# A change to a kernel

A Trainium2 kernel in Tile. Each change is traced through the code before it is run; then its result is given, and at the end why.

## The inputs

From the reference program:

~~~python
D_MODEL = 1024
BATCH = 1
SEQ = 512
DEPTH = 2
GRID_W = 64
CTX_LEN = 256
N_MIXERS = 4
EPS = 1e-6
F32 = jnp.float32
ML_HEADS = 4
ML_DK = 256
ML_DV = 512
ML_QK = ML_HEADS * ML_DK
ML_INNER = ML_HEADS * ML_DV
ML_CHUNK = 64
ML_SPLITS = (ML_QK, 2 * ML_QK, 2 * ML_QK + ML_INNER, 2 * ML_QK + 2 * ML_INNER, 2 * ML_QK + 3 * ML_INNER)
ML_PROJ = 2 * ML_QK + 3 * ML_INNER + 4 * ML_HEADS
AT_HEADS = 16
AT_KV_HEADS = 4
AT_GROUP = AT_HEADS // AT_KV_HEADS
AT_HEAD_DIM = 64
AT_WINDOW = 128
AT_BLOCK = 128
AT_Q = AT_HEADS * AT_HEAD_DIM
AT_KV = AT_KV_HEADS * AT_HEAD_DIM
AT_SPLITS = (AT_Q, AT_Q + AT_KV, AT_Q + 2 * AT_KV)
AT_PROJ = 2 * AT_Q + 2 * AT_KV
ROPE_BASE = 10000.0
SC_WIDTH = D_MODEL
SC_KSIZE = 3
SC_PROJ = 4 * SC_WIDTH
HG_EXPAND = 128
HG_HEADS = D_MODEL // HG_EXPAND
HG_FDIM = HG_HEADS * HG_EXPAND
HG_IDIM = D_MODEL
HG_HEAD_I = HG_IDIM // HG_HEADS
HG_CHUNK = 64
HG_SPLITS = (HG_FDIM, 2 * HG_FDIM, 3 * HG_FDIM, 3 * HG_FDIM + HG_IDIM)
def setup_inputs(seed: int = 0) -> dict:
    key = jax.random.key(seed)
    ks = iter(jax.random.split(key, 40))
    def nrm(shape, scale):
        return scale * jax.random.normal(next(ks), shape, F32)
    n_a, n_b, n_c, n_d = (_layers_of(m) for m in range(N_MIXERS))
    d = D_MODEL
    f_bias = jnp.linspace(3.0, 6.0, ML_HEADS, dtype=F32)
    ml_gate_b = jnp.stack([nrm((n_a, ML_HEADS), 0.1), f_bias + nrm((n_a, ML_HEADS), 0.1),
                           nrm((n_a, ML_HEADS), 0.1), f_bias + nrm((n_a, ML_HEADS), 0.1)], axis=1)
    return {
        'x': nrm((BATCH, SEQ, d), 1.0),
        'c': nrm((BATCH, d), 1.0),
        'ctx': nrm((BATCH, CTX_LEN, d), 1.0),
        'c_ctx': nrm((d,), 1.0),
        'ada_w': nrm((DEPTH, d, 3 * d), 0.5 * d ** -0.5),
        'ada_b': nrm((DEPTH, 3 * d), 0.02),
        'norm_g': 1.0 + nrm((DEPTH, d), 0.02),
        'ml_w_in': nrm((n_a, d, ML_PROJ), d ** -0.5),
        'ml_gate_b': ml_gate_b,
        'ml_head_g': 1.0 + nrm((n_a, ML_INNER), 0.02),
        'ml_w_out': nrm((n_a, ML_INNER, d), ML_INNER ** -0.5),
        'at_w_in': nrm((n_b, d, AT_PROJ), d ** -0.5),
        'at_q_g': 1.0 + nrm((n_b, AT_HEAD_DIM), 0.02),
        'at_k_g': 1.0 + nrm((n_b, AT_HEAD_DIM), 0.02),
        'at_sink': nrm((n_b, AT_HEADS), 1.0),
        'at_w_out': nrm((n_b, AT_Q, d), AT_Q ** -0.5),
        'sc_w_in': nrm((n_c, d, SC_PROJ), d ** -0.5),
        'sc_conv_w': nrm((n_c, SC_KSIZE, SC_WIDTH), SC_KSIZE ** -0.5),
        'sc_conv_b': nrm((n_c, SC_WIDTH), 0.02),
        'sc_w_out': nrm((n_c, SC_WIDTH, d), SC_WIDTH ** -0.5),
        'hg_w_in': nrm((n_d, d, HG_PROJ), d ** -0.5),
        'hg_f_b': nrm((n_d, 2, HG_FDIM), 0.1),
        'hg_lb': nrm((n_d, 2, DEPTH, HG_FDIM), 0.1),
        'hg_head_g': 1.0 + nrm((n_d, HG_IDIM), 0.02),
        'hg_w_out': nrm((n_d, HG_IDIM, d), HG_IDIM ** -0.5),
    }
def setup_inputs(seed=0):
    import zlib
    import numpy as np
    out = dict(_drawn_inputs(seed))
    spreads = {}
    factors = {'ada_b': 3.611,
     'norm_g': 8.0,
     'ml_head_g': 8.0,
     'at_q_g': 8.0,
     'at_k_g': 8.0,
     'at_sink': 8.0}
    for name, (base, spread) in spreads.items():
        noise = np.random.default_rng([zlib.crc32(name.encode()), seed]).standard_normal(out[name].shape)
        drawn = base * np.exp(spread * noise) if base else spread * noise
        out[name] = __import__('jax').numpy.asarray(drawn.astype(out[name].dtype))
    for name, factor in factors.items():
        out[name] = (out[name] * factor).astype(out[name].dtype)
    return out
~~~

## The kernel

This version passes the check below. Parts that the changes do not touch are left out, as marked.

~~~python
from contextlib import ExitStack
import concourse.bass as bass
import concourse.tile as tile
from concourse import mybir
from concourse.masks import make_identity
from concourse._compat import with_exitstack
F32 = mybir.dt.float32
F32R = mybir.dt.float32r
BF16 = mybir.dt.bfloat16
I32 = mybir.dt.int32
AF = mybir.ActivationFunctionType
ALU = mybir.AluOpType
AX = mybir.AxisListType
P = 128
D = 1024
KT = D // P
TL = 512
TC = 256
T = TL + TC
EPS = 1e-6
NH0 = 4
MAGIC = 196608.0
CLAMP = 30.0
NEG = -30000.0
BIG = -(2.0**100)
RS0 = 1.34 * 2.0**62
PASSES = ((0, 0), (0, 1), (1, 0))
@with_exitstack
def hybrid_kernel(ctx: ExitStack, tc: tile.TileContext, a: dict, out: bass.AP, dbg=None):
    nc = tc.nc
    ve, se, ge, te, sy = nc.vector, nc.scalar, nc.gpsimd, nc.tensor, nc.sync
    dbg = dbg or {}
    sb = ctx.enter_context(tc.tile_pool(name="sb", bufs=1))
    dr = ctx.enter_context(tc.tile_pool(name="dr", bufs=1, space=bass.MemoryType.DRAM))
    sb0 = tc.alloc_tile_pool(name="sb0", bufs=1, reuse_waits="tile")
    ps0 = tc.alloc_tile_pool(name="ps0", bufs=1, space=bass.MemoryType.PSUM, reuse_waits="tile")
    cnt = [0]
    def mk(pool, shape, dt, tag, bufs=1, name=None):
        cnt[0] += 1
        return pool.tile(shape, dt, tag=tag, bufs=bufs, name=f"{name or tag}{cnt[0]}")
    def t_(shape, dt, tag, bufs=1):
        return mk(sb, shape, dt, tag, bufs)
    def t0(shape, dt, tag, bufs=1):
        return mk(sb0, shape, dt, tag, bufs)
    def big(name):
        return mk(ps0, [P, 1024], F32, "big", 3, name)
    def ch(name):
        return mk(ps0, [P, 1024], F32, "ch", 1, name)
    def tmp(n=T, dt=F32):
        return t0([P, n], dt, "tmp", 5)
    def f32(ap):
        return ap.bitcast(F32)
    def copy(eng, dst, src):
        if eng is se:
            se.copy(dst, src)
        else:
            eng.tensor_copy(dst, src)
    def split(src, hi, lo, he=None, le=None):
        copy(he or se, hi, src)
        return (le or ve).tensor_sub(lo, src, f32(hi))
    def tri(dst, src, d, nb):
        sgn = 1 - 2 * d
        ge.affine_select(out=dst, in_=src, pattern=[[0, nb], [sgn, P]], compare_op=ALU.is_ge,
                         fill=NEG, base=0, channel_multiplier=-sgn)
# ... lines 65 to 72 left out
    def ada0(i):
        st = stage[i % 11]
        sy.dma_start(st, a["ada"][0, i // 2, :, 1 - i % 2])
        return st
# ... lines 77 to 81 left out
    def load_x():
        xs = [t_([P, 4, T], F32, n) for n in ("xa", "xb")]
        for j in range(KT):
            sy.dma_start(xs[j // 4][:, j % 4], a["xin"][:, j])
        return xs, [xs[j // 4][:, j % 4] for j in range(KT)]
# ... lines 87 to 109 left out
    modc = t_([P, 2, 3, KT, 2], F32, "modc")
    bp1 = t_([P, 2, KT], F32, "bp1")
    ve.tensor_scalar(bp1, adab[:, :, 1], 1.0, None, op0=ALU.add)
    def load_w(src, le=None, he=None, raw=None):
        if raw is None:
            raw = t_([P, 1024], F32, "wraw", 2)
        sy.dma_start(raw, src)
        hi = t_([P, 1024], F32R, "whi", 3)
        lo = t_([P, 1024], F32R, "wlo", 3)
        split(raw, hi, lo, he, le)
        return [w.rearrange("p (k c) -> p k c", k=4) for w in (hi, lo)]
    def load_unit(arr, le=None):
        return [load_w(arr[hf], le) for hf in range(2)]
    def after(*insts):
        st = ExitStack()
        for i in insts:
            st.enter_context(tc.issue_after(getattr(i, "ins", i)))
        return st
    def mm3(outs, w, ms, first, last):
        for i, (s, m) in enumerate(PASSES):
            for o, mv in zip(outs, ms):
                te.matmul(o, w[s], mv[m], start=first and i == 0, stop=last and i == 2)
    def rsqrt(dst, v, y, w, prev=None):
        if prev is not None:
            with after(prev):
                tbl = se.preload_act_table_set("natural_log_exp_and_others")
            with after(tbl):
                se.activation(y, v, AF.Ln)
        else:
            se.activation(y, v, AF.Ln)
        exp = se.activation(y, y, AF.Exp, scale=-0.5)
        ve.tensor_mul(w, y, y)
        ve.scalar_tensor_tensor(w, w, -0.5, v, ALU.mult, ALU.mult)
        return exp, ve.scalar_tensor_tensor(dst, w, 1.5, y, ALU.add, ALU.mult)
    def dots(layer, part, j, src, c2, vecs=(0, 1), pool=()):
        for v in vecs:
            if v in pool:
                ge.tensor_mul(src, src, c2[:, v])
                se.activation(src, src, AF.Copy, accum_out=modc[:, layer, part, j, v : v + 1])
                continue
            junk = t0([P, 1024], BF16, "junk", 1)
            ve.tensor_tensor_reduce(
                out=junk, in0=src, in1=c2[:, v], scale=1.0, scalar=0.0,
                op0=ALU.mult, op1=ALU.add, accum_out=modc[:, layer, part, j, v : v + 1])
    def mod_fix(layer, part, j, nv=2):
        m = modc[:, layer, part, j, 0:nv]
        if part == 1:
            ve.tensor_scalar(m, m, bp1[:, layer, j : j + 1], ng[:, layer, j : j + 1], op0=ALU.add, op1=ALU.mult)
        else:
            ve.tensor_scalar(m, m, adab[:, layer, part, j : j + 1], None, op0=ALU.add)
    HL = HC = None
    def hparts(k, lat=True, cx=True):
        r = []
        if lat:
            r.append((HL[:, 0, k], HL[:, 1, k]))
        if cx:
            r.append((HC[:, 0, k], HC[:, 1, k]))
        return r
# ... lines 168 to 186 left out
    HL = t_([P, 2, KT, TL], F32R, "HL")
    HC = t_([P, 2, KT, TC], F32R, "HC")
# ... lines 189 to 200 left out
    for j in range(KT):
# ... lines 202 to 211 left out
        mul = (ge if j else ve).tensor_mul(xr, x[j], rstd)
# ... lines 213 to 220 left out
        for u in range(2):
            w = wq[u][j // 4]
            for f in range(2):
                c = slice(f * P, (f + 1) * P)
                mm3([acc[u][:, f * TL : (f + 1) * TL]], (w[0][:, j % 4, c], w[1][:, j % 4, c]), hparts(j, cx=False), st, sp)
                for i, (wi, m) in enumerate(PASSES):
                    te.matmul(acc[2][:, u * TL + f * TC : u * TL + (f + 1) * TC], w[wi][:, j % 4, c], HC[:, m, j],
                              start=False, stop=sp and f == 1 and i == 2)
    qkp = t0([P, 6144], F32R, "qkp")
    qk = qkp.rearrange("p (m f t) -> p m f t", m=4, f=2)
    for u in range(2):
        for f in range(2):
            split(acc[2][:, u * TL + f * TC : u * TL + (f + 1) * TC], qk[:, 2 * u, f, TL:T], qk[:, 2 * u + 1, f, TL:T])
    for f in range(2):
        for u in range(2):
            evac = split(acc[u][:, f * TL : (f + 1) * TL], qk[:, 2 * u, f, 0:TL], qk[:, 2 * u + 1, f, 0:TL])
    negM_d = dr.tile([64, T], F32, name="negM_d")
    mexp_d = dr.tile([64, T], F32, name="mexp_d")
    gcol = t0([P, 6, 8], F32, "gcol")
    ebcol = t0([P, 6, 8], F32, "ebcol")
    def gates(pg):
# ... lines 242 to 245 left out
        se.activation(i_, pg[64:128, 0:T], AF.Identity, bias=gb[64:128])
        ve.tensor_scalar(t2, f, CLAMP, 0.0, op0=ALU.add, op1=ALU.min)
        ve.tensor_scalar(f, f, -CLAMP, None, op0=ALU.max)
        se.activation(f, f, AF.Exp, scale=-1.0)
        se.activation(f, f, AF.Ln, bias=1.0)
        ve.tensor_sub(f, t2, f)
        ve.tensor_scalar(t2, f, MAGIC, MAGIC, op0=ALU.add, op1=ALU.subtract)
        ve.tensor_sub(f, f, t2)
        def scan(dst, src, op):
            for r, (c0, l0) in ((slice(0, 32), (slice(TL, T), slice(0, TL))),
                                (slice(32, 64), (slice(T - 1, TL - 1, -1), slice(TL - 1, None, -1)))):
                ve.tensor_tensor_scan(dst[r, c0], src[r, c0], src[r, c0], 0.0, op0=op, op1=ALU.bypass)
                last = dst[r, T - 1 : T] if r.start == 0 else dst[r, TL : TL + 1]
                ve.tensor_tensor_scan(dst[r, l0], src[r, l0], src[r, l0], last, op0=op, op1=ALU.bypass)
        scan(t3, t2, ALU.add)
        scan(t2, f, ALU.add)
        fa, fb = t3, t2
        ve.tensor_scalar(f, i_, MAGIC, MAGIC, op0=ALU.add, op1=ALU.subtract)
        ve.tensor_sub(i_, i_, f)
        ve.tensor_sub(f, f, fa)
# ... lines 266 to 270 left out
        se.activation(fa, fa, AF.Exp, scale=-1.0)
        ve.tensor_scalar(t4, t4, -1.0, None, op0=ALU.mult)
        sy.dma_start(negM_d, t4)
        sy.dma_start(mexp_d, fa)
        for src, dst in ((f, gcol), (i_, ebcol)):
            pt = ch("pgt")
# ... lines 277 to 279 left out
            for d in range(2):
                gates.last = ve.tensor_copy(dst[:, :, 4 * d : 4 * d + 4], p3[:, :, 32 * d : 32 * d + 4])
    def proj_ft(unit, f, name):
        pb = big(name)
        for k in range(KT):
            hi, lo = unit[k // 4]
            c = slice(f * P, (f + 1) * P)
            mm3((pb[:, 0:TL], pb[:, TL:T]), (hi[:, k % 4, c], lo[:, k % 4, c]), hparts(k), k == 0, k == KT - 1)
        return pb
    def q_k(h):
        qkp = t0([P, 6144], F32R, "qkp")
        v = qkp.rearrange("p (m f t) -> p m f t", m=4, f=2)
        for u in range(2):
            unit = load_unit(a["w0"][h, u])
            for f in range(2):
                pb = proj_ft(unit, f, "pqk")
                split(pb[:, 0:T], v[:, 2 * u, f], v[:, 2 * u + 1, f])
        return qkp, v
    def scores(v):
        s = t0([P, 3584], F32, "s")
        for b in (4, 5, 0, 1, 2, 3):
            pb = big("psc")
            ks = slice(b * P, (b + 1) * P)
            for f in range(2):
                w = (v[:, 2, f, ks], v[:, 3, f, ks])
                lat, cx = [[(v[:, 0, f, l:r], v[:, 1, f, l:r])] for l, r in ((0, TL), (TL, T))]
                if b < 4:
                    mm3((pb[:, 0:TL],), w, lat, f == 0, f == 1)
                else:
                    mm3((pb[:, 0:TL], pb[:, TL:T]), w, lat + cx, f == 0, f == 1)
            o, n = (b * TL, TL) if b < 4 else (2048 + (b - 4) * T, T)
            scores.last = se.mul(s[:, o : o + n], pb[:, 0:n], 0.0625)
        return s
    def decay(h, s, qkp):
        nM, nD = [None, None], [None, None]
        pbt = t0([P, 1792], F32, "pb")
        S4, S5 = s[:, 2048 : 2048 + T], s[:, 2048 + T : 2048 + 2 * T]
        B4, B5 = pbt[:, 512:1152], pbt[:, 1152:1792]
        def col(t, b, d):
            return t[:, b, 4 * d + h : 4 * d + h + 1]
        def rows(d):
            nM[d] = t0([P, T], F32, f"bc{d}")
            sy.dma_start(nM[d], negM_d[32 * d + h : 32 * d + h + 1].partition_broadcast(P))
            sy.dma_start(rowt[32 * d : 32 * d + 1], mexp_d[32 * d + h : 32 * d + h + 1])
            nD[d] = tmp()
            tri(nD[d].rearrange("p (b t) -> p b t", t=P), nM[d].rearrange("p (b t) -> p b t", t=P), d, 6)
        def ebl(d, b, *ranges):
            e = tmp()
            l, r = b * P, (b + 1) * P
            se.activation(e[:, l:r], nD[d][:, l:r], AF.Exp, bias=col(gcol, b, d))
            for lo, hi in ranges:
                se.activation(e[:, lo:hi], nM[d][:, lo:hi], AF.Exp, bias=col(gcol, b, d))
            return e
        def mul(dst, e, d, b, s_ap):
            ve.scalar_tensor_tensor(dst, e, col(ebcol, b, d), s_ap, ALU.mult, ALU.mult)
        n = 0
        def den_split(acc):
            hl = [tmp(T, F32R), tmp(T, F32R)]
            split(acc, hl[0], hl[1])
            return hl
        def den_mm(d, hl):
            nonlocal n
            for i in range(2):
                for lo, hi in ((0, TL), (TL, T)):
                    te.matmul(pd[:, lo:hi], sel[d], hl[i][:, lo:hi], start=(n == 0), stop=(n == 3))
                n += 1
        rows(1)
        acc = tmp()
        e = ebl(1, 4, (0, TL))
        mul(B4, e[:, 0:640], 1, 4, S4[:, 0:640])
        e = ebl(1, 5, (0, 640))
        mul(B5[:, 0:TL], e[:, 0:TL], 1, 5, S5[:, 0:TL])
        mul(S5[:, TL:640], e[:, TL:640], 1, 5, S5[:, TL:640])
        mul(B5[:, TL:640], e[:, 640:T], 1, 5, S5[:, 640:T])
        ge.tensor_add(acc[:, 0:TL], B4[:, 0:TL], B5[:, 0:TL])
        ge.tensor_add(acc[:, TL:640], B4[:, TL:640], S5[:, TL:640])
        ge.tensor_copy(acc[:, 640:T], B5[:, TL:640])
        for b in range(4):
            sj = s[:, b * TL : (b + 1) * TL]
            l, r = b * P, (b + 1) * P
            e = ebl(1, b, *([(0, l)] if b else []))
            mul(pbt[:, l:r], e[:, l:r], 1, b, sj[:, l:r])
            if b:
                mul(sj[:, 0:l], e[:, 0:l], 1, b, sj[:, 0:l])
                ge.tensor_add(acc[:, 0:l], acc[:, 0:l], sj[:, 0:l])
        ge.tensor_add(acc[:, 0:TL], acc[:, 0:TL], pbt[:, 0:TL])
        hl = den_split(acc)
        yield
        pd = ch("pden")
        den_mm(1, hl)
        rows(0)
        acc = tmp()
        e = ebl(0, 4, (0, TL), (640, T))
        mul(S4, e, 0, 4, S4)
        e = ebl(0, 5, (0, TL))
        mul(S5[:, 0:TL], e[:, 0:TL], 0, 5, S5[:, 0:TL])
        mul(S5[:, 640:T], e[:, 640:T], 0, 5, S5[:, 640:T])
        ge.tensor_add(acc[:, 0:TL], S4[:, 0:TL], S5[:, 0:TL])
        ge.tensor_copy(acc[:, TL:640], S4[:, TL:640])
        ge.tensor_add(acc[:, 640:T], S4[:, 640:T], S5[:, 640:T])
        for b in range(4):
            sj = s[:, b * TL : (b + 1) * TL]
            l, r = b * P, (b + 1) * P
            e = ebl(0, b, *([(r, TL)] if b < 3 else []))
            mul(sj[:, l:TL], e[:, l:TL], 0, b, sj[:, l:TL])
            ge.tensor_add(acc[:, l:TL], acc[:, l:TL], sj[:, l:TL])
        hl = den_split(acc)
        yield
        den_mm(0, hl)
        den = tmp()[0:64]
# ... lines 390 to 418 left out
        for b in (4, 5, 0, 1, 2, 3):
            o, n = (b * TL, TL) if b < 4 else (2048 + (b - 4) * T, T)
            hi, lo = qkp[:, o : o + n], plo[b]
            split(s[:, o : o + n], hi, lo, se, ge if b in (4, 0, 2) else ve)
            pl[b] = (hi, lo)
        yield pl
    def v_proj(h, vv):
        for u in range(2):
            unit = load_unit(a["w0"][h, 2 + u], ge)
            for tp in range(3):
                pb = big("pv")
                pbv = pb.rearrange("p (b c) -> p b c", b=2)
                for b in range(2):
                    n = 2 * tp + b
                    for k in range(KT):
                        hk = [(HL[:, m, k, n * P : (n + 1) * P] if n < 4 else HC[:, m, k, (n - 4) * P : (n - 3) * P])
                              for m in range(2)]
                        w = unit[k // 4]
                        mm3((pbv[:, b, 0:256],), hk, [(w[0][:, k % 4], w[1][:, k % 4])], k == 0, k == KT - 1)
                split(pbv[:, :, 0:256], *[m[:, 2 * tp : 2 * tp + 2, u * 256 : (u + 1) * 256] for m in vv])
                yield
    def pv(vv, pl, s):
        H = s[:, 0 : 4 * T].rearrange("p (e t) -> p e t", e=4)
        ss = tmp()
        for e in range(4):
            pb = big("ppv")
            ec = slice(e * P, (e + 1) * P)
            for n, b in enumerate((4, 5, 0, 1, 2, 3)):
                hi, lo = pl[b]
                for i, (v, m) in enumerate(((0, hi), (0, lo), (1, hi))):
                    te.matmul(pb[:, 0:TL], vv[v][:, b, ec], m[:, 0:TL], start=(n == 0 and i == 0), stop=(n == 5 and i == 2))
                    if b >= 4:
                        te.matmul(pb[:, TL:T], vv[v][:, b, ec], m[:, TL:T], start=(n == 0 and i == 0), stop=(n == 1 and i == 2))
            se.copy(H[:, e], pb[:, 0:T])
            if e == 0:
# ... lines 454 to 458 left out
        hl = [tmp(T, F32R), tmp(T, F32R)]
        split(ss, hl[0], hl[1])
        pb = ch("pss")
        for i in range(2):
            for lo, hi in ((0, TL), (TL, T)):
                te.matmul(pb[:, lo:hi], onesr, hl[i][:, lo:hi], start=(i == 0), stop=(i == 1))
        v = tmp()
        ve.tensor_scalar(v, pb[:, 0:T], 1.0 / 512, EPS, op0=ALU.mult, op1=ALU.add)
        r = t0([P, T], F32, "bc0")
        rsqrt(r, v, tmp(), tmp(), lastsq)
        for e in range(4):
            (ge if e % 2 else ve).tensor_mul(H[:, e], H[:, e], r)
        return H
    def o_z(h, finish, pre=None):
        if h:
            so_t = t0([P, 1536], F32, "pb")
            so_t = [so_t[:, 0:T], so_t[:, T : 2 * T]]
        else:
            xb = t_([P, 4, T], F32, "xb")
            so_t = [xb[:, 0], xb[:, 1]]
        for half in range(2):
            uo = load_unit(a["w0"][h, 4 + 2 * half])
            so = []
            for f in range(2):
# ... lines 483 to 486 left out
                if pre:
                    pre(2 * half + f, t)
            yield
            uz = load_unit(a["w0"][h, 5 + 2 * half])
            for f in range(2):
                e = 2 * half + f
                pb = proj_ft(uz, f, "pz")
                t = tmp() if h else xb[:, 2 + f]
                for l, r in [(TL, T), (0, TL)] if h == 3 and e == 3 else [(0, T)]:
                    se.activation(t[:, l:r], pb[:, l:r], AF.Tanh, scale=0.5)
                    ve.scalar_tensor_tensor(t[:, l:r], t[:, l:r], 1.0, pb[:, l:r], ALU.add, ALU.mult)
                    finish(e, t, so[f], l, r)
            yield
    def w_out(h, g, parts, done=None, ws=None):
        for u in range(4):
            hi, lo = ws[u] if ws else load_w(a["wo0"][h, u], ge)
            for f in range(2):
                dt = 2 * u + f
                pb = big("pwo")
                c = slice(f * P, (f + 1) * P)
                for e in range(4):
                    mm3([pb[:, l:r] for _, l, r in parts], (hi[:, e, c], lo[:, e, c]),
                        [(g[0][:, e, l:r], g[1][:, e, l:r]) for _, l, r in parts], e == 0, e == 3)
                for v, l, r in parts:
                    ve.scalar_tensor_tensor(x[dt][:, l:r], pb[:, l:r], modc[:, 0, 2, dt, v : v + 1], x[dt][:, l:r],
                                            ALU.mult, ALU.add)
                if done:
                    done(dt)
            yield
    LAT, CTX = (0, 0, TL), (1, TL, T)
    def run(gen):
        for _ in gen:
            pass
    gates(pg)
    s = scores(qk)
    ve.tensor_scalar(hg, hg, 0.25, None, op0=ALU.mult)
    todo = [(0, 2, j, 2) for j in range(KT)] + [(1, p, j, 2 if p < 2 else 1) for p in range(3) for j in range(KT)]
    stage = [vga[:, 2048:3072], t0([P, 1024], F32, "qkt")]
    def mods(n):
        for _ in range(min(n, len(todo))):
            layer, part, j, nv = todo.pop(0)
            st = stage[len(todo) % 2]
            sy.dma_start(st, a["ada"][layer, j, :, part])
            dots(layer, part, j, st, c2, range(nv), pool=(1,) if len(todo) > 18 else ())
            mod_fix(layer, part, j, nv)
    xa = t_([P, 4, T], F32, "xa")
    def keep(e, t, so, l, r):
        ve.scalar_tensor_tensor(xa[:, e], so, 1.0, t, ALU.add, ALU.mult)
    dec = decay(0, s, qkp)
    oz = o_z(0, keep)
    next(dec)
    next(oz)
    with after(gates.last, scores.last):
        mods(4)
    next(oz)
    next(dec)
    mods(6)
    next(oz)
    next(oz)
    pl = next(dec)
    stage[1] = t0([P, 1024], F32, "pb")
    mods(4)
# ... lines 549 to 553 left out
    H = pv(vv, pl, s)
    g = [m.rearrange("p (e t) -> p e t", e=4) for m in (t0([P, 3072], F32R, "vga"), vgb)]
    for e in range(4):
        t = tmp()
        ve.scalar_tensor_tensor(t, xa[:, e], hg[:, e : e + 1], H[:, e], ALU.mult, ALU.mult)
        split(t, g[0][:, e], g[1][:, e])
    xs, x = load_x()
    for h in range(1, NH0):
        qkp, qk = q_k(h)
        wo = w_out(h - 1, g, (LAT, CTX))
        next(wo)
        s = scores(qk)
        dec = decay(h, s, qkp)
        next(dec)
        next(wo)
        next(wo)
        next(dec)
        next(wo)
        vgs = [t0([P, 3072], F32R, n) for n in ("vga", "vgb")]
        vv = [m.rearrange("p (t e) -> p t e", t=6) for m in vgs]
        vp = v_proj(h, vv)
        next(vp)
        pl = next(dec)
        run(vp)
        H = pv(vv, pl, s)
        g = [m.rearrange("p (e t) -> p e t", e=4) for m in vgs]
        def pre(e, so, H=H):
            ve.scalar_tensor_tensor(so, so, 1.0, H[:, e], ALU.add, ALU.mult)
        def gated(e, t, so, l, r, g=g, h=h):
            t = t[:, l:r]
            ve.scalar_tensor_tensor(t, t, hg[:, 4 * h + e : 4 * h + e + 1], so[:, l:r], ALU.mult, ALU.mult)
            split(t, g[0][:, e, l:r], g[1][:, e, l:r])
        run(o_z(h, gated, pre))
    def sums(part, ss):
        _, l, r = part
        def done(dt):
            if dt == 0:
                se.activation(ss, x[0][:, l:r], AF.Square)
            else:
                sq = tmp()[:, 0 : r - l]
                done.last = se.activation(sq, x[dt][:, l:r], AF.Square)
                ve.tensor_add(ss, ss, sq)
        return done
    def norm1(part, ss, h1, prev):
        v, l, r = part
        n = r - l
        pb = ch("pstat")[:, 0:n]
        te.matmul(pb, ones, ss, start=True, stop=True)
        w = tmp()[:, 0:n]
        ve.tensor_scalar(w, pb, 1.0 / D, EPS, op0=ALU.mult, op1=ALU.add)
        rsqrt(ss, w, tmp()[:, 0:n], tmp()[:, 0:n], prev)
        for j in range(KT):
            xr, hf = tmp()[:, 0:n], tmp()[:, 0:n]
            (ge if j % 3 else ve).tensor_mul(xr, x[j][:, l:r], ss)
            ve.tensor_scalar(hf, xr, modc[:, 1, 1, j, v : v + 1], modc[:, 1, 0, j, v : v + 1], op0=ALU.mult, op1=ALU.add)
            split(hf, h1[:, 0, j], h1[:, 1, j])
    ssc, ssl = t0([P, TC], F32, "bc0"), t0([P, TL], F32, "bc1")
    w3a, w3s = t0([P, 6, 4, 256], F32R, "qkp"), t0([P, 3584], F32R, "s")
    w3b = w3s[:, 0:2048].rearrange("p (m k c) -> p m k c", m=2, k=4)
    ws = []
    for u in range(4):
        hi, lo = (w3a[:, 2 * u], w3a[:, 2 * u + 1]) if u < 3 else (w3b[:, 0], w3b[:, 1])
        raw = t_([P, 1024], F32, "wraw", 2)
        sy.dma_start(raw, a["wo0"][3, u])
        split(raw.rearrange("p (k c) -> p k c", k=4), hi, lo)
        ws.append((hi, lo))
    kunit = load_unit(a["w1"][0])
    vunit = [load_w(a["w1"][1, 0])]
    pbt = t0([P, 1792], F32R, "pb")
    raw = t_([P, 1024], F32, "wraw", 2)
    sy.dma_start(raw, a["w1"][1, 1])
    vh = [pbt[:, 0:1024], w3s[:, 2048:3072]]
    split(raw, *vh)
    vunit.append([m.rearrange("p (k c) -> p k c", k=4) for m in vh])
    sums_c, sums_l = sums(CTX, ssc), sums(LAT, ssl)
    run(w_out(3, g, (CTX,), sums_c, ws))
    HC = t_([P, 2, KT, TC], F32R, "HC")
    norm1(CTX, ssc, HC, sums_c.last)
    run(w_out(3, g, (LAT,), sums_l, ws))
    HL = t_([P, 2, KT, TL], F32R, "HL")
    norm1(LAT, ssl, HL, sums_l.last)
    ps0.release()
    sb0.release()
    sb1 = tc.alloc_tile_pool(name="sb1", bufs=1, reuse_waits="tile")
    ps1 = tc.alloc_tile_pool(name="ps1", bufs=1, space=bass.MemoryType.PSUM, reuse_waits="tile")
    def t1(shape, dt, tag, bufs=1):
        return mk(sb1, shape, dt, tag, bufs)
    def tmp1():
        return t1([P, TL], F32, "tmp1", 4)
    def bank(name, tag="b1", bufs=2):
        return mk(ps1, [P, 512], F32, tag, bufs, name)
    sy.dma_start(xs[0][:, :, TL:T], a["cs"])
    cos, sin = xs[0][:, 0:2, TL:T], xs[0][:, 2:4, TL:T]
    def two(ap):
        return ap.rearrange("p (a b) -> p a b", a=2)
    gn = t1([P, 4], F32, "gn")
    sy.dma_start(gn, a["gn"])
    ve.tensor_scalar(gn[:, 0:2], gn[:, 0:2], 0.125, None, op0=ALU.mult)
    snk = t1([P, 16], F32, "snk")
    sy.dma_start(snk, a["snk"].partition_broadcast(P))
    nsnk = t1([P, 16], F32, "nsnk")
    ve.tensor_scalar(nsnk, snk, -1.0, None, op0=ALU.mult)
    bd = t1([P, P], F32, "bd")
    sy.dma_start(bd, a["bd"])
    mraw = t1([P, 3, P], F32, "tmp1", 4)
    ge.memset(mraw, 0.0)
    for i in range(2):
        sgn = 1 - 2 * i
        ge.affine_select(out=mraw[:, 2 * i], in_=mraw[:, 2 * i], pattern=[[sgn, P]], compare_op=ALU.is_ge, fill=BIG,
                         base=0, channel_multiplier=-sgn)
# ... lines 664 to 666 left out
    ve.tensor_copy(identr, ident)
    def proj1(unit, cx, dsts):
        for k in range(KT):
            w = unit[k // 4]
            for f, dst in enumerate(dsts):
                c = slice(f * P, (f + 1) * P)
                mm3((dst,), (w[0][:, k % 4, c], w[1][:, k % 4, c]), hparts(k, lat=not cx, cx=cx), k == 0, k == KT - 1)
    def heads4(unit, cx, g0, en):
        n = TC if cx else TL
        pa, pb = bank("Lq")[:, 0:n], bank("Lq")[:, 0:n]
        proj1(unit, cx, (pa, pb))
        qa, qb = t1([P, TL], F32, "qa")[:, 0:n], t1([P, TL], F32, "qb")[:, 0:n]
        s0, s1 = tmp1()[:, 0:n], tmp1()[:, 0:n]
        se.activation(s0, pa, AF.Square)
        se.mul(qa, pa, gn[:, g0 : g0 + 1])
        lastsq = se.activation(s1, pb, AF.Square)
        se.mul(qb, pb, gn[:, g0 + 1 : g0 + 2])
        en.tensor_add(s0, s0, s1)
        return qa, qb, s0, lastsq
    def rope(qa, qb, en):
        t, u = tmp1(), tmp1()
        en.tensor_mul(two(u), two(qb), sin)
        en.tensor_mul(two(t), two(qa), sin)
        en.tensor_mul(two(qa), two(qa), cos)
        en.tensor_mul(two(qb), two(qb), cos)
        ve.tensor_sub(qa, qa, u)
        ve.tensor_add(qb, qb, t)
    def regroup(qa, qb, n):
        hl = dr.tile([2, 64, 4, n], F32, name=f"hl{cnt[0]}")
        hi = t1([P, 2, TL], F32R, "qhi")[:, :, 0:n]
        for o, q in enumerate((qa, qb)):
            lo = q.bitcast(F32R)
            split(q, hi[:, o], lo)
            for m, src in enumerate((hi[:, o], lo)):
                sy.dma_start(hl[m, 32 * o : 32 * o + 32].rearrange("q i t -> (q i) t"), f32(src))
        return hl
    K1 = t1([P, 2, T], F32R, "K1")
    K2 = t1([P, 4, T], F32R, "K2")
    V = t1([P, 6, 4, P], F32R, "V")
    def keys(unit, part):
        v, l, r = part
        n = r - l
        qa, qb, s0, lastsq = heads4(unit, v == 1, 2, ve)
        yield
        pn = bank("Lss")[:, 0:n]
        te.matmul(pn, bd, s0, start=True, stop=True)
        v_, y, w = tmp1()[:, 0:n], tmp1()[:, 0:n], tmp1()[:, 0:n]
        ve.tensor_scalar(v_, pn, 1.0 / 64, EPS, op0=ALU.mult, op1=ALU.add)
        rsqrt(w, v_, y, w, lastsq)
        ve.tensor_mul(qa, qa, w)
# ... lines 717 to 720 left out
        for odd in range(2):
            b = 64 * odd
            for dst, m, p in ((K2[:, odd::2, l:r], 1, b), (K2[:, odd::2, l:r], 0, 64 - b), (K1[:, :, l:r], 0, b)):
                ge.dma_start(dst[p : p + 64], hl[m, :, odd::2])
        yield
    def values(unit, blocks):
        for b in blocks:
            pv_ = bank("Lv", "loc", 2)[:, 0:256]
            for k in range(KT):
                hk = [(HL[:, m, k, b * P : (b + 1) * P] if b < 4 else HC[:, m, k, (b - 4) * P : (b - 3) * P])
                      for m in range(2)]
                w = unit[k // 4]
                mm3((pv_,), hk, [(w[0][:, k % 4], w[1][:, k % 4])], k == 0, k == KT - 1)
            p3 = pv_.rearrange("p (g e) -> p g e", g=4)
            split(p3, V[:, b, :, 0:64], V[:, b, :, 64:128])
    def queries(g):
        unit = load_unit(a["w1"][2 + 2 * g], ge if g else ve)
        qa, qb, s0, _ = heads4(unit, False, 0, ge if g else ve)
        yield
        pn = bank("Lss")[:, 0:16]
        for n in range(4):
            te.matmul(pn[:, 4 * n : 4 * n + 4], s0[:, n * P : (n + 1) * P], bd[:, 0:4], start=True, stop=True)
        nrm = t1([P, 3, 16], F32, "nrm", 2)
        v, y, w = nrm[:, 0], nrm[:, 1], nrm[:, 2]
        ve.tensor_scalar(v, pn, 1.0 / 64, EPS, op0=ALU.mult, op1=ALU.add)
        ve.tensor_scalar(y.bitcast(I32), v.bitcast(I32), 1, 0x3FFFFFFF, op0=ALU.logical_shift_right, op1=ALU.bitwise_xor)
        ve.tensor_scalar(y, y, RS0, None, op0=ALU.mult)
        for _ in range(3):
            ve.tensor_mul(w, y, y)
            ve.scalar_tensor_tensor(w, w, -0.5, v, ALU.mult, ALU.mult)
            ve.scalar_tensor_tensor(y, w, 1.5, y, ALU.add, ALU.mult)
        rope(qa, qb, ge if g else ve)
        hl = regroup(qa, qb, TL)
        Q = t1([P, 4, TL], F32R, "Q", 2)
        for m in range(2):
            p = 64 * (m ^ g % 2)
            ge.dma_start(Q[p : p + 64], hl[m])
        yield Q, y
    kc = keys(kunit, CTX)
    next(kc)
    values(vunit, (4, 5))
    vh = t1([P, 2, 4, 256], F32R, "Q", 2)
    raw = t_([P, 1024], F32, "wraw", 2)
    sy.dma_start(raw, a["w1"][1, 1])
    split(raw.rearrange("p (k c) -> p k c", k=4), vh[:, 0], vh[:, 1])
    vunit[1] = (vh[:, 0], vh[:, 1])
    kl = keys(kunit, LAT)
    next(kc)
    next(kl)
    next(kl)
    q0 = queries(0)
    next(q0)
    values(vunit, (0, 1, 2, 3))
    Qs, szs, Gs, wos = {0: next(q0)}, {}, {}, {}
    prow = t_([P, 6, 640], F32, "HC")
    prow2 = t1([P, 2, 640], F32, "prow2")
    prn = [0]
    szt = t1([P, 4, TC], F32, "szt")
    def prob():
        i = prn[0] % 8
        prn[0] += 1
        return prow[:, i] if i < 6 else prow2[:, i - 6]
    def gate_z(g):
        unit = load_unit(a["w1"][3 + 2 * g], ge if g else ve)
        sz = xs[1][:, :, TL:T] if g % 2 else szt
        for f in range(2):
            pz = bank("Lz")
            for k in range(KT):
                w = unit[k // 4]
                c = slice(f * P, (f + 1) * P)
                mm3((pz,), (w[0][:, k % 4, c], w[1][:, k % 4, c]), hparts(k, cx=False), k == 0, k == KT - 1)
            t = sz[:, 2 * f : 2 * f + 2]
            se.activation(t, two(pz), AF.Tanh, scale=0.5)
            ve.scalar_tensor_tensor(t, t, 1.0, two(pz), ALU.add, ALU.mult)
            yield sz
    def front(g, n, Q, rq):
        base = slice(0, 64) if g % 2 == 0 else slice(64, 128)
        lo_b, hi_b = max(n - 1, 0), min(n + 1, 3)
        c0, c1 = (lo_b - n + 1) * P, (hi_b - n + 2) * P
        k0, k1 = lo_b * P, (hi_b + 1) * P
        ts = slice(n * P, (n + 1) * P)
        nmx = t1([P, 3, 4], F32, "negm", 3)
        sums = t1([P, 2, 4], F32, "sums", 3)
        pr = [prob() for _ in range(4)]
        for p2 in range(2):
            pc = bank("Lcx", "cx", 1)
            locs = []
            for e in range(2):
                i = 2 * p2 + e
                lc = bank("Lsc", "loc", 2)
                locs.append(lc)
                te.matmul(lc[:, c0:c1], Q[:, i, ts], K2[:, g, k0:k1], start=True, stop=False)
                te.matmul(lc[:, c0:c1], Q[base, i, ts], K1[base, g // 2, k0:k1], start=False, stop=False)
                if 0 < n < 3:
                    lv = lc.rearrange("p (b t) -> p b t", b=2)[:, :, 0:P]
                    te.matmul(lv, identr, mask[:, 0:3:2], start=False, stop=True)
                elif n == 0:
                    te.matmul(lc[:, P : 3 * P], identr, mask[:, 1:3], start=False, stop=True)
                else:
                    te.matmul(lc[:, 0 : 2 * P], identr, mask[:, 0:2], start=False, stop=True)
                dst = pc[:, e * TC : (e + 1) * TC]
                te.matmul(dst, Q[:, i, ts], K2[:, g, TL:T], start=True, stop=False)
                te.matmul(dst, Q[base, i, ts], K1[base, g // 2, TL:T], start=False, stop=True)
                ve.tensor_reduce(nmx[:, 0, i : i + 1], lc[:, c0:c1], axis=AX.X, op=ALU.max, negate=True)
            ve.tensor_reduce(nmx[:, 1, 2 * p2 : 2 * p2 + 2], pc.rearrange("p (e c) -> p e c", e=2),
                             axis=AX.X, op=ALU.max, negate=True)
            h2 = slice(2 * p2, 2 * p2 + 2)
            nm2 = nmx[:, 2, h2]
            ve.tensor_tensor(nm2, nmx[:, 0, h2], nmx[:, 1, h2], op=ALU.min)
            ve.tensor_mul(nm2, nm2, rq[:, 4 * n + 2 * p2 : 4 * n + 2 * p2 + 2])
            ve.tensor_tensor(nm2, nm2, nsnk[:, 4 * g + 2 * p2 : 4 * g + 2 * p2 + 2], op=ALU.min)
            for e in range(2):
                i = 2 * p2 + e
                nm, r = nmx[:, 2, i : i + 1], rq[:, 4 * n + i : 4 * n + i + 1]
                se.activation(pr[i][:, c0:c1], locs[e][:, c0:c1], AF.Exp, bias=nm, scale=r, accum_out=sums[:, 0, i : i + 1])
                se.activation(pr[i][:, 384:640], pc[:, e * TC : (e + 1) * TC], AF.Exp, bias=nm, scale=r,
                              accum_out=sums[:, 1, i : i + 1])
        es = t1([P, 4], F32, "es", 2)
        ve.tensor_add(es, snk[:, 4 * g : 4 * g + 4], nmx[:, 2])
        se.activation(es, es, AF.Exp)
        ve.tensor_add(es, es, sums[:, 0])
        ve.tensor_add(es, es, sums[:, 1])
        ve.reciprocal(es, es)
        for i in range(4):
            for l, r in ([(c0, 640)] if n < 3 else [(c0, c1), (384, 640)]):
                ve.tensor_scalar(pr[i][:, l:r], pr[i][:, l:r], es[:, i : i + 1], None, op0=ALU.mult)
        return pr
    def back(g, n, pr, sz, G):
        lo_b, hi_b = max(n - 1, 0), min(n + 1, 3)
        c0, c1 = (lo_b - n + 1) * P, (hi_b - n + 2) * P
        ts = slice(n * P, (n + 1) * P)
        po = bank("Lpv", "po", 1)
        blocks = [(c, lo_b + i) for i, c in enumerate(range(c0, c1, P))] + [(384, 4), (512, 5)]
        for bi, (c, kb) in enumerate(blocks):
            pt = bank("LT", "T", 2)
            for i in range(4):
                te.transpose(pt[:, i * P : (i + 1) * P], pr[i][:, c : c + P], ident)
            hl = t1([P, 2, 512], F32R, "PT", 2)
            split(pt, hl[:, 0], hl[:, 1])
            for m in range(2):
                te.matmul(po, V[:, kb, g], hl[:, m], start=(bi == 0 and m == 0), stop=(bi == len(blocks) - 1 and m == 1))
        ot = t1([P, 2, P], F32, "ot")
        o2 = t1([P, 2, P], F32, "o2")
        pov = po.rearrange("p (a b t) -> p a b t", a=2, b=2)
        for e in range(2):
            pp = slice(64 * e, 64 * e + 64)
            se.copy(ot[pp], pov[0:64, :, e])
            ve.tensor_add(o2[pp], ot[pp], pov[64:128, :, e])
        ve.scalar_tensor_tensor(o2, o2, 0.5, sz[:, n // 2 : 4 : 2, P * (n % 2) : P * (n % 2) + P], ALU.mult, ALU.mult)
        split(o2, G[:, 0, :, ts], G[:, 1, :, ts])
    def w_out1(g, G):
        for u in range(2):
            w = [m.rearrange("p a b -> p (a b)").rearrange("p (e c) -> p e c", e=2) for m in load_w(a["wo1"][g, u], ge)]
            for f in range(4):
                dt = 4 * u + f
                pb = bank("Lwo")
                c = slice(f * P, (f + 1) * P)
                for e in range(2):
                    mm3((pb,), (w[0][:, e, c], w[1][:, e, c]), [(G[:, 0, e], G[:, 1, e])], e == 0, e == 1)
                ve.scalar_tensor_tensor(x[dt][:, 0:TL], pb, modc[:, 1, 2, dt, 0:1], x[dt][:, 0:TL], ALU.mult, ALU.add)
                if g == 3:
                    sy.dma_start(out[dt], x[dt][:, 0:TL])
            yield
    steps = [(g, n) for g in range(4) for n in range(4)]
    z0 = gate_z(0)
    next(z0)
    szs[0] = next(z0)
    pr = front(0, 0, *Qs[0])
    qg = zg = None
    for i, (g, n) in enumerate(steps):
        if n == 0:
            Gs[g] = t1([P, 2, 2, TL], F32R, "G", 2)
            if g < 3:
                qg, zg = queries(g + 1), gate_z(g + 1)
        if i + 1 < len(steps):
            g1 = steps[i + 1][0]
            nxt = front(*steps[i + 1], *Qs[g1])
        back(g, n, pr, szs[g], Gs[g])
        pr = nxt
        if g < 3:
            if n == 0:
                next(qg)
            elif n == 1:
                next(zg)
                Qs[g + 1] = next(qg)
            elif n == 2:
                szs[g + 1] = next(zg)
        if g and n >= 2:
            next(wos[g - 1])
        if n == 3:
            wos[g] = w_out1(g, Gs[g])
    run(wos[3])
    ps1.release()
    sb1.release()
def layout(inp):
    import numpy as np
    d = {}
    C = np.ascontiguousarray
    xx = np.concatenate([inp["x"][0], inp["ctx"][0]], 0)
    d["xin"] = C(xx.T.reshape(KT, P, T).transpose(1, 0, 2))
    d["cc"] = C(np.concatenate([inp["c"], inp["c_ctx"][None]], 0))
    d["ada"] = C(inp["ada_w"].transpose(0, 2, 1).reshape(2, 3, KT, P, D).transpose(0, 2, 3, 1, 4))
    d["adab"] = C(inp["ada_b"].reshape(2, 3, KT, P).transpose(3, 0, 1, 2))
    d["ng"] = C(inp["norm_g"].reshape(2, KT, P).transpose(2, 0, 1))
    d["hg"] = C(inp["ml_head_g"][0].reshape(16, P).T)
    def unit(w):
        return w.reshape(2, 4, P, 256).transpose(0, 2, 1, 3).reshape(2, P, 1024)
    w = inp["ml_w_in"][0]
    u0 = []
    for h in range(NH0):
        q, k = w[:, 256 * h : 256 * h + 256], w[:, 1024 + 256 * h : 1280 + 256 * h]
        vv, o, z = (w[:, 2048 * (i + 1) + 512 * h : 2048 * (i + 1) + 512 * h + 512] for i in range(3))
        u0.append([unit(m) for m in (q, k, vv[:, :256], vv[:, 256:], o[:, :256], z[:, :256], o[:, 256:], z[:, 256:])])
    d["w0"] = C(np.array(u0))
    wg = np.zeros((KT, P, P), np.float32)
    gb = np.zeros((P, 1), np.float32)
    g = w[:, 8192:].reshape(KT, P, 4, 4)
    for r, j in ((0, 1), (32, 3), (64, 0), (96, 2)):
        wg[:, :, r : r + 4] = g[:, :, j]
        gb[r : r + 4, 0] = inp["ml_gate_b"][0, j]
    d["wg"] = C(wg.transpose(1, 0, 2).reshape(P, 1024))
    d["gb"] = gb
    d["wo0"] = C(inp["ml_w_out"][0].reshape(4, 4, P, 4, 256).transpose(0, 3, 2, 1, 4).reshape(4, 4, P, 1024))
    w = inp["at_w_in"][0]
    idx = np.arange(64).reshape(2, 32)
    def pick(c0, g):
        cols = [c0 + 64 * (4 * g + i) + idx[o] for o in range(2) for i in range(4)]
        cols = np.array(cols).reshape(2, 4, 32).transpose(0, 2, 1)
        return unit(w[:, cols.reshape(-1)])
    u1 = [pick(1024, 0), unit(w[:, 1280:1536])]
    for g in range(4):
        u1 += [pick(0, g), unit(w[:, 1536 + 256 * g : 1792 + 256 * g])]
    d["w1"] = C(np.array(u1))
    d["wo1"] = C(inp["at_w_out"][0].reshape(4, 2, P, 2, 512).transpose(0, 3, 2, 1, 4).reshape(4, 2, P, 1024))
    qg, kg = inp["at_q_g"][0].reshape(2, 32), inp["at_k_g"][0].reshape(2, 32)
    d["gn"] = C(np.stack([np.repeat(v, 4) for v in (qg[0], qg[1], kg[0], kg[1])], 1))
    d["bd"] = np.tile(np.eye(4, dtype=np.float32), (32, 32))
    d["snk"] = C(inp["at_sink"][0:1])
    t = np.arange(TL)
    freqs = np.power(np.float32(10000.0), -np.arange(16, dtype=np.float32) / np.float32(16))
    ang = np.concatenate([(t // 64).astype(np.float32)[:, None] * freqs, (t % 64).astype(np.float32)[:, None] * freqs], 1)
    d["cs"] = C(np.stack([np.repeat(np.cos(ang).T, 4, 0), np.repeat(np.sin(ang).T, 4, 0)], 1).astype(np.float32).reshape(P, 4, 256))
    return d
def kernel(**inputs):
# ... lines 965 to 967 left out
    arrays = layout({k: _np.asarray(v) for k, v in inputs.items()})
    nc = _bacc.Bacc("TRN2", target_bir_lowering=False, num_devices=1)
    aps = {k: nc.dram_tensor(k, v.shape, mybir.dt.from_np(v.dtype), kind="ExternalInput").ap() for k, v in arrays.items()}
    o = nc.dram_tensor("out_0_dram", (KT, P, TL), F32, kind="ExternalOutput").ap()
# ... lines 972 to 974 left out
    y = r.results[0]["out_0_dram"]
    return _np.ascontiguousarray(y.reshape(D, TL).T)[None]
~~~

## The check

Each version is built for the chip and then run in the instruction-level simulator with its race detector on. The run must end, and the outputs must be finite and agree with the reference within bounds. A version can fail by a data race, a semaphore race, a deadlock, NaN or inf, wrong values, a read of memory that it has not written, or a refusal by the build. The simulator fills memory that was never written with NaN and refuses most reads of bytes that still belong to an earlier tile. Tile gives a tile its slot at its first write; tiles of one tag take their slots in the order in which the code first writes them, while other ready work may be reordered; a deadlock over slots is found when the kernel is built.

## Change 1, to the kernel above

~~~diff
--- before.py
+++ after.py
@@ -783,13 +783,16 @@
     def gate_z(g):
         unit = load_unit(a["w1"][3 + 2 * g], ge if g else ve)
         sz = xs[1][:, :, TL:T] if g % 2 else szt
-        for f in range(2):
+        for half in range(2):
             pz = bank("Lz")
-            for k in range(KT):
-                w = unit[k // 4]
-                c = slice(f * P, (f + 1) * P)
-                mm3((pz,), (w[0][:, k % 4, c], w[1][:, k % 4, c]), hparts(k, cx=False), k == 0, k == KT - 1)
-            t = sz[:, 2 * f : 2 * f + 2]
+            ts = slice(256 * half, 256 * half + 256)
+            for f in range(2):
+                for k in range(KT):
+                    w = unit[k // 4]
+                    c = slice(f * P, (f + 1) * P)
+                    mm3((two(pz)[:, f],), (w[0][:, k % 4, c], w[1][:, k % 4, c]), [(HL[:, 0, k, ts], HL[:, 1, k, ts])],
+                        k == 0, k == KT - 1)
+            t = sz[:, half : 4 : 2]
             se.activation(t, two(pz), AF.Tanh, scale=0.5)
             ve.scalar_tensor_tensor(t, t, 1.0, two(pz), ALU.add, ALU.mult)
             yield sz
@@ -843,7 +846,11 @@
         ve.reciprocal(es, es)
         for i in range(4):
             for l, r in ([(c0, 640)] if n < 3 else [(c0, c1), (384, 640)]):
-                ve.tensor_scalar(pr[i][:, l:r], pr[i][:, l:r], es[:, i : i + 1], None, op0=ALU.mult)
+                row, k = pr[i][:, l:r], es[:, i : i + 1]
+                if i == 0:
+                    se.mul(row, row, k)
+                else:
+                    ve.tensor_scalar(row, row, k, None, op0=ALU.mult)
         return pr
     def back(g, n, pr, sz, G):
         lo_b, hi_b = max(n - 1, 0), min(n + 1, 3)
@@ -866,8 +873,11 @@
             pp = slice(64 * e, 64 * e + 64)
             se.copy(ot[pp], pov[0:64, :, e])
             ve.tensor_add(o2[pp], ot[pp], pov[64:128, :, e])
-        ve.scalar_tensor_tensor(o2, o2, 0.5, sz[:, n // 2 : 4 : 2, P * (n % 2) : P * (n % 2) + P], ALU.mult, ALU.mult)
-        split(o2, G[:, 0, :, ts], G[:, 1, :, ts])
+        last = (g, n) in LASTS
+        en = ve if last else ge
+        en.tensor_mul(o2, o2, sz[:, n // 2 : 4 : 2, P * (n % 2) : P * (n % 2) + P])
+        split(o2, G[:, 0, :, ts], G[:, 1, :, ts], se if last else ge, en)
+    ve.tensor_scalar(modc[:, 1, 2], modc[:, 1, 2], 0.5, None, op0=ALU.mult)
     def w_out1(g, G):
         for u in range(2):
             w = [m.rearrange("p a b -> p (a b)").rearrange("p (e c) -> p e c", e=2) for m in load_w(a["wo1"][g, u], ge)]
@@ -878,9 +888,27 @@
                 for e in range(2):
                     mm3((pb,), (w[0][:, e, c], w[1][:, e, c]), [(G[:, 0, e], G[:, 1, e])], e == 0, e == 1)
                 ve.scalar_tensor_tensor(x[dt][:, 0:TL], pb, modc[:, 1, 2, dt, 0:1], x[dt][:, 0:TL], ALU.mult, ALU.add)
-                if g == 3:
-                    sy.dma_start(out[dt], x[dt][:, 0:TL])
             yield
+    def w_out_last(G):
+        ws = [[m.rearrange("p a b -> p (a b)").rearrange("p (e c) -> p e c", e=2) for m in load_w(a["wo1"][3, u], ge)]
+              for u in range(2)]
+        for half in range(2):
+            ts = slice(256 * half, 256 * half + 256)
+            for u, w in enumerate(ws):
+                for fp in range(2):
+                    pb = bank("Lwo")
+                    for b in range(2):
+                        c = slice((2 * fp + b) * P, (2 * fp + b + 1) * P)
+                        for e in range(2):
+                            mm3((two(pb)[:, b],), (w[0][:, e, c], w[1][:, e, c]), [(G[:, 0, e, ts], G[:, 1, e, ts])],
+                                e == 0, e == 1)
+                    for b in range(2):
+                        dt = 4 * u + 2 * fp + b
+                        ve.scalar_tensor_tensor(x[dt][:, ts], two(pb)[:, b], modc[:, 1, 2, dt, 0:1], x[dt][:, ts],
+                                                ALU.mult, ALU.add)
+                        sy.dma_start(out[dt][:, ts], x[dt][:, ts])
+                yield
+    LASTS = ((3, 1), (3, 3))
     steps = [(g, n) for g in range(4) for n in range(4)]
     z0 = gate_z(0)
     next(z0)
@@ -907,9 +935,12 @@
                 szs[g + 1] = next(zg)
         if g and n >= 2:
             next(wos[g - 1])
-        if n == 3:
+        if n == 3 and g < 3:
             wos[g] = w_out1(g, Gs[g])
-    run(wos[3])
+        if g == 3 and n == 1:
+            wos[3] = w_out_last(Gs[3])
+        if g == 3 and n == 3:
+            run(wos[3])
     ps1.release()
     sb1.release()
 def layout(inp):
~~~

### Trace

**Step 1. The hunks in order.**
- gate_z: the outer loop is now token half, the inner loop f. One `bank("Lz")` (tag b1, 2 bufs) holds two 256-column groups. The destination becomes `sz[:, half : 4 : 2]`.
- front: row i == 0 is scaled by `se.mul(row, row, k)`; the others stay on the Vector engine.
- back: `o2` is multiplied by sz without the 0.5, on GpSimd or Vector. The split into G uses `ge, ge`, or `se, ve` at LASTS.
- A new line after back: `ve.tensor_scalar(modc[:, 1, 2], modc[:, 1, 2], 0.5, ...)`, over KT x 2 columns.
- w_out1: its output DMA goes.
- w_out_last: new. It loads two weight units (whi/wlo, 3 bufs each), works by half, and writes `out[dt][:, ts]`.
- Main loop: `wos[3]` is created at (3,1) and run at (3,3).

**Step 2. gate_z indices.** The question is whether sz keeps its layout. Before, `sz[:, 2f : 2f+2]` received the token halves, so entry 2f+half held feature block f and token half `half`. Now `two(pz)[:, f]` holds block f for tokens 256*half to 256*half+255, and `sz[:, half:4:2]` names entries half and half+2. For half=0 these are entries 0 and 2; for half=1 they are 1 and 3. The mapping is the same. back reads `sz[:, n // 2 : 4 : 2, ...]`, so n=0,1 need entries 0 and 2, and n=2,3 need 1 and 3. All four are written after two yields, and `szs[g+1]` is taken at the second yield.

**Step 3. Accumulation groups in one bank.** f=0 issues 8 k x 3 passes = 24 matmuls into columns 0:256, then f=1 issues 24 into columns 256:512. The start at f=1, k=0 clears the written bits of the whole bank. The Trainium skill's PSUM page states that this clears bits and not data. f=0 has had its last matmul by then, so nothing accumulates there later. The read of `two(pz)` comes after both groups. Each operand pair matches: one output, one `(HL[:, 0, k, ts], HL[:, 1, k, ts])`, 256 columns each.

**Step 4. se.mul in front.** Is a per-partition scale legal for this call? `se.mul(qa, pa, gn[:, g0 : g0 + 1])` has the same form, and ScalarE takes a [128,1] scale. For n=0, c0=128 and c1=384, so row 128:640 was written by the two Exp calls (128:384 and 384:640). For n=1 and 2, 0:384 and 384:640 cover 0:640. For n=3, c0=0, c1=256, and the ranges (0,256) and (384,640) skip the gap that this step's Exp calls do not write. `es` comes from `ve.reciprocal`, and Tile draws the wait across engines.

**Step 5. back on GpSimd.** Could an operand lie in PSUM? `o2` is a t1 tile, sz is szt or xs[1], and G is a t1 tile: all SBUF. `po` is read only by `se.copy` and `ve.tensor_add`. In `split(..., ge, ge)`, copy takes the branch `eng.tensor_copy(dst, src)` with F32R output, and tensor_sub writes F32R as `load_unit(..., ge)` already does. The Trainium skill does not say how GpSimd rounds to F32R. The subtraction reads `f32(hi)`, so lo carries whatever the copy removed. That leaves a small uncertainty over the copy's rounding. Consecutive Pool instructions here use the same partitions.

**Step 6. The moved 0.5.** Mathematically, G is now twice as large and the gate factor is halved. The scaling line executes once, before any w_out1 or w_out_last body runs. Both read `modc[:, 1, 2, dt, 0:1]`. Layer 0's gate is `modc[:, 0, 2]` and is not touched. norm1 reads parts 0 and 1 of layer 1, also untouched. The values in column 0 are therefore right.

**Step 7. Who wrote every byte the scaling line reads?** The tile is `modc = t_([P, 2, 3, KT, 2], ...)`, so `modc[:, 1, 2]` is [P, 8, 2]: vectors v=0 and v=1 for each j. The writers are dots and mod_fix. The list is `[(1, p, j, 2 if p < 2 else 1) for p in range(3) ...]`, so for p=2 every entry has nv=1.
- (1,2,0,1) calls `dots(1, 2, 0, st, c2, range(1), ...)`, which writes `modc[:, 1, 2, 0, 0:1]` only.
- mod_fix then uses `m = modc[:, layer, part, j, 0:nv]`, one column again.
- A middle trip, j=4, writes `modc[:, 1, 2, 4, 0:1]`.
- The last trip, j=7, writes `modc[:, 1, 2, 7, 0:1]`.

Eight columns with v=1 have no writer in the printed lines. Could an earlier path fill them? `ada0` reads `a["ada"][0, i // 2, :, 1 - i % 2]`, layer 0 parts 1 and 0. modc has its own tag in pool sb, and no printed line clears it. The lines left out between its allocation and the loop, and near the mods calls, cannot be checked. The printed todo list, though, is the one that produces layer 1 part 2.

The old code read only `modc[:, 1, 2, dt, 0:1]`, so the missing column did not matter. The new tensor_scalar names both columns of each pair. Eight of its 16 elements per partition are memory never written, filled with NaN. Its result in those columns reaches no output, since later reads take 0:1, but the read itself is what the check refuses.

**Step 8. w_out_last.** For u=0,1, fp=0,1 and b=0,1, dt = 4u+2fp+b runs over 0..7, with column block 2fp+b; this equals the old f. In a bank, b=0 finishes its e=0,1 groups before b=1 starts, and the Vector reads follow. ws keeps two hi and two lo tiles live against 3 slots each, and no further load_w follows. Both halves of every `out[dt]` are written: 256+256 = 512 columns.

**Step 9. Generator order.** At (3,2) and (3,3), `next(wos[2])` finishes u=0 and u=1 of group 2. `run(wos[3])` follows the last back, so all of G[3] has been written. LASTS is defined before the first call of back. At (3,3) `nxt` is stale and is never used.

**Step 10. Weighing.** The layout, bank groups, slots and output coverage close. What remains is step 7: `ve.tensor_scalar(modc[:, 1, 2], ...)` reads the v=1 columns, which the nv=1 entries never write. It does not depend on the schedule, and it is met before any w_out1 result. The forecast is a read of never-written memory. The same event could be reported as a NaN on the way, but its cause is the unwritten column. An unseen clear of modc is the only way out.

Verdict before the run: it reads memory that it has not written, or goes out of bounds (chance of passing: 7 in 100).

### Result

The version read memory that it had not written, or went out of bounds.

~~~text
RuntimeError: Attempt to read data for sbuf tensor modc20_114 (id: 25) accessed memory that's partially uninitialized
~~~

## Trying a fix

Step 7 of the trace found this fault. The message's modc20_114 is the tile modc, and "partially uninitialized" fits the eight v=1 columns of modc[:, 1, 2], left unwritten by the nv=1 entries. The scaling has to name only column 0, the one that both output projections read.

~~~diff
--- before.py
+++ after.py
@@ -878,5 +878,5 @@
         en.tensor_mul(o2, o2, sz[:, n // 2 : 4 : 2, P * (n % 2) : P * (n % 2) + P])
         split(o2, G[:, 0, :, ts], G[:, 1, :, ts], se if last else ge, en)
-    ve.tensor_scalar(modc[:, 1, 2], modc[:, 1, 2], 0.5, None, op0=ALU.mult)
+    ve.tensor_scalar(modc[:, 1, 2, :, 0:1], modc[:, 1, 2, :, 0:1], 0.5, None, op0=ALU.mult)
     def w_out1(g, G):
         for u in range(2):
~~~

The patched line reads and writes eight elements per partition, one per j, all produced by the layer 1 part 2 entries, and every later gate read takes 0:1. The slice keeps both operands in one shape with a step of two. No space or slot changes. The remaining risk is a second fault hidden behind this read: GpSimd's rounding into F32R, or the slots and order of w_out_last. Steps 8 and 9 hold on the printed code, so a pass is likely. Chance of passing: 88 in 100.

The patched version passed the check.

The run confirms that the one-line patch cures the read: the scaling now names only written elements, and the 0.5 still reaches each gate value used. It adds no order and gives up no part of the change, and the printed code shows no other place to mend. The patched version was not run on a chip. The other hunks passed together, and none is proven alone.

## Why change 1 failed

The rule that decides the case is that no Vector instruction may read SBUF memory never written, even when its result there goes unused. It comes from the check's text and the message. Before the change, the column-by-column gate reads kept to what was written. By the code a chip would not be harmed (not run): the operation is elementwise, and each v = 1 result stays in its own unused column.

The trace in hindsight. The forecast of the trace was right, and step 7 decided it: its walk through `todo` and its count of unwritten elements recount correctly. Step 7 left open whether left-out lines fill or clear the v = 1 columns, and step 10 called this the only way out; the message settles that they are not all filled. Step 5 left open how GpSimd rounds to F32R. The patched version keeps that split, so the simulator accepts it within the bounds; the chip's rounding stays not run.

To carry over. When a change makes an operation read more of a tile than was read before, as one operation over a whole slice of a table does here, list the writers of every element that it newly reads, including loops whose count varies per part as `nv` does here, even if the extra results are never used.
